# A change to a kernel

A Trainium2 kernel in raw Bass. Each change is traced through the code before it is run; then its result is given, and at the end why.

## The inputs

From the reference program:

~~~python
D_MODEL = 1024
BATCH = 1
SEQ = 256
DEPTH = 1
N_MEM = 256
HEAD_DIM = 64
N_GMLP_GROUPS = 6
N_FOX_HEADS = 6
N_MEM_HEADS = 4
D_GMLP = N_GMLP_GROUPS * HEAD_DIM
D_FOX = N_FOX_HEADS * HEAD_DIM
D_MEMQ = N_MEM_HEADS * HEAD_DIM
D_MIX = D_GMLP + D_FOX + D_MEMQ
D_IN = 2 * D_GMLP + 3 * D_FOX + N_FOX_HEADS + D_MEMQ
CHUNK = 128
Q_BLOCK = 128
D_FF = 4 * D_MODEL
RMS_EPS = 1e-6
NEG_INF = -1e30
DEPTH_2 = 2
N_MIXERS = 2
A_HEADS = 16
A_KV_HEADS = 2
A_HEAD_DIM = 64
WINDOW = 128
BLOCK = 128
NUM_BUCKETS = 32
MAX_DISTANCE = 128
B_HEADS = 16
Q_LORA = 256
KV_LORA = 128
QK_NOPE = 64
QK_ROPE = 32
V_DIM = 64
ROPE_BASE = 10000.0
D_FF_2 = 2816
EPS = 1e-6
NEG = -1e30
N_A_LAYERS = (DEPTH_2 + 1) // 2
N_B_LAYERS = DEPTH_2 // 2
A_IN_COLS = (A_HEADS + 2 * A_KV_HEADS) * A_HEAD_DIM
B_IN_COLS = Q_LORA + KV_LORA + QK_ROPE
_drawn_inputs = setup_inputs
def setup_inputs(seed=0):
    out = dict(first_inputs(seed))
    for name, value in second_inputs(seed + 1).items():
        if name != "x":
            out[name + "_2"] = value
    return out
def setup_inputs(seed=0):
    import zlib
    import numpy as np
    out = dict(_drawn_inputs(seed))
    spreads = {}
    factors = {'norm_mem': 8.0,
     'gmlp_v_norm': 3.056,
     'ffn_norm1_2': 3.314,
     'mix_norm_2': 3.024,
     'ffn_norm2_2': 3.421,
     'a_q_gain_2': 8.0,
     'a_k_gain_2': 8.0,
     'a_sinks_2': 4.31,
     'b_q_norm_2': 8.0,
     'b_kv_norm_2': 5.047,
     'b_q_gain_2': 8.0,
     'b_k_gain_2': 8.0}
    for name, (base, spread) in spreads.items():
        noise = np.random.default_rng([zlib.crc32(name.encode()), seed]).standard_normal(out[name].shape)
        drawn = base * np.exp(spread * noise) if base else spread * noise
        out[name] = __import__('jax').numpy.asarray(drawn.astype(out[name].dtype))
    for name, factor in factors.items():
        out[name] = (out[name] * factor).astype(out[name].dtype)
    return out
~~~

## The kernel

This version passes the check below. Parts that the changes do not touch are left out, as marked.

~~~python
import math
from contextlib import ExitStack
import concourse.bass as bass
from concourse import mybir
F32 = mybir.dt.float32
F32R = mybir.dt.float32r
I32 = mybir.dt.int32
ALU = mybir.AluOpType
ACT = mybir.ActivationFunctionType
AX = mybir.AxisListType
P = 128
TT = 2
TOK = TT * P
# ... lines 14 to 22 left out
def build(nc, i, out):
    blocks = []
    first = {}
# ... lines 26 to 52 left out
        first[stage] = len(blocks)
# ... lines 54 to 69 left out
    if "MB" in STAGES:
        first["b_in"] = len(blocks)
# ... lines 72 to 83 left out
    with ExitStack() as ctx:
# ... lines 85 to 92 left out
        h_both = sb("h_both", [P, KD, 2, TOK], F32R)
        h_hi, h_lo = h_both[:, :, 0, :], h_both[:, :, 1, :]
# ... lines 95 to 98 left out
        act_hi = sb("act_hi", [P, 3, 512], F32R)
        act_lo = sb("act_lo", [P, 3, 512], F32R)
# ... lines 101 to 105 left out
        ident = sb("ident", [P, P])
# ... lines 107 to 113 left out
        ps = ctx.enter_context(nc.psum_tensor("ps", [P, 8, 512], F32))
        landed = [sem(f"landed{s}") for s in range(RAW)]
        hi_ready = sem("hi_ready")
        lo_ready = sem("lo_ready")
        block_used = sem("block_used")
# ... lines 119 to 134 left out
        norm_rstd = sem("norm_rstd")
# ... lines 136 to 159 left out
        def parts(b):
            return view(w_hi, b % RING, shape(b)), view(w_lo, b % RING, shape(b))
        def load(b, source=None, turn=0):
            if b >= RAW:
                nc.sync.wait_ge(lo_ready, b - RAW + 1 + RAW * turn)
# ... lines 165 to 171 left out
        def round_block(b, turn=0):
            if b >= NB:
                return
            if b >= RING:
                nc.scalar.wait_ge(block_used, b - RING + 1 + RAW * turn)
            nc.scalar.wait_ge(landed[b % RAW], 16 * (b // RAW + 1) + 16 * turn)
            n = size(b)
            nc.scalar.copy(w_hi[:, b % RING, 0:n], raw[:, b % RAW, 0:n]).then_inc(hi_ready, 1)
        def split_block(b, turn=0):
            if b >= NB:
                return
            nc.vector.wait_ge(hi_ready, b + 1 + RAW * turn)
            n = size(b)
            nc.vector.tensor_tensor(w_lo[:, b % RING, 0:n], raw[:, b % RAW, 0:n],
                                    w_hi[:, b % RING, 0:n].bitcast(F32), ALU.subtract).then_inc(lo_ready, 1)
        QUARTERS = 4
        def split_quarter(b, quarter):
# ... lines 189 to 191 left out
            cols = slice(quarter * n, (quarter + 1) * n)
            last = nc.vector.tensor_tensor(w_lo[:, b % RING, cols], raw[:, b % RAW, cols],
                                           w_hi[:, b % RING, cols].bitcast(F32), ALU.subtract)
            if quarter == QUARTERS - 1:
                last.then_inc(lo_ready, 1)
        def product(to, still, moving, start, stop):
            nc.tensor.matmul(to, still[0], moving[0], start=start, stop=False, skip_group_check=True)
            nc.tensor.matmul(to, still[0], moving[1], start=False, stop=False, skip_group_check=True)
            return nc.tensor.matmul(to, still[1], moving[0], start=False, stop=stop, skip_group_check=True)
        def features_out(b, to, kn=KD, turn=0, wait_h=None):
            nc.tensor.wait_ge(lo_ready, b + 1 + RAW * turn)
            hi, lo = parts(b)
            k_n, cols = shape(b)
            for f in range(cols // P):
                for k in range(k_n):
                    if wait_h is not None and f == 0 and k % 2 == 0:
                        nc.tensor.wait_ge(h_lo_ready, wait_h + k // 2 + 1)
                    last = product(to(f), (hi[:, k, f * P:(f + 1) * P], lo[:, k, f * P:(f + 1) * P]),
                                   (h_hi[:, k, :], h_lo[:, k, :]), k == 0, k == k_n - 1)
            last.then_inc(block_used, 1)
        def wide_features_out(b, bank, turn=0, wait_h=None):
            nc.tensor.wait_ge(lo_ready, b + 1 + RAW * turn)
            hi, lo = parts(b)
            for f in range(2):
                for k in range(KD):
                    if wait_h is not None and f == 0 and k % 2 == 0:
                        nc.tensor.wait_ge(h_lo_ready, wait_h + k // 2 + 1)
                    nc.tensor.matmul(ps[:, bank + f, :], hi[:, k, f * P:(f + 1) * P], h_both[:, k, :, :].rearrange("p a b -> p (a b)"),
                                     start=k == 0, stop=False, skip_group_check=True)
                    last = nc.tensor.matmul(ps[:, bank + f, 0:TOK], lo[:, k, f * P:(f + 1) * P], h_both[:, k, 0, :],
                                            start=False, stop=k == KD - 1, skip_group_check=True)
            last.then_inc(block_used, 1)
        def sum_halves(to, bank):
            return nc.vector.tensor_reduce(to.rearrange("p (f t) -> p f t", f=2),
                                           ps[:, bank:bank + 2, :].rearrange("p f (h t) -> p f t h", h=2), AX.X, ALU.add)
        def tokens_out(b, to, turn=0, wait_h=None, h0=0, wait_k=None, half_done=None, before=None, half_count=1):
            nc.tensor.wait_ge(lo_ready, b + 1 + RAW * turn)
            hi, lo = parts(b)
            k_n, cols = shape(b)
            order = (1, 0) if wait_k is not None else (0, 1)
            for t in order:
                if before and t == order[1]:
                    before()
                for c in range(0, cols, 512):
                    w = min(512, cols - c)
                    for k in range(k_n):
                        if wait_h is not None and t == order[0] and c == 0 and k % 2 == 0:
                            nc.tensor.wait_ge(h_lo_ready, wait_h + k // 2 + 1)
                        if wait_k is not None and t == order[0] and c == 0:
                            wait_k(k)
                        last = product(to(t, c, w), (h_hi[:, h0 + k, t * P:(t + 1) * P], h_lo[:, h0 + k, t * P:(t + 1) * P]),
                                       (hi[:, k, c:c + w], lo[:, k, c:c + w]), k == 0, k == k_n - 1)
                if half_done and t == 0:
                    last.then_inc(half_done, half_count)
            last.then_inc(block_used, 1)
        def y_bank(r, t):
            return (6, 0)[t] if STAGES[r][0] == "M" else 4 + 2 * t
        def turn_bank(n):
            return 2 if n in (2, 5, 8) else 0
        squares = {"h": 0, "y": 0}
        def junk_free():
            if squares["h"]:
# ... lines 254 to 265 left out
        def rsqrt_pool(to, sums_of, count, done, eps=EPS, negate=False):
            n = sums_of.shape[1]
            pool_then(nc.gpsimd.tensor_scalar(to, sums_of, 1.0 / count, eps, ALU.mult, ALU.add))
            last = nc.gpsimd.tensor_tensor(to, to, halves[:, 0:n], ALU.pow)
            if negate:
                pool_then(last)
                last = nc.gpsimd.tensor_scalar(to, to, -1.0, None, ALU.mult)
            last.then_inc(done, 1)
        def norm_pool(n):
            for t in range(TT):
                c = 2 * n + t
                nc.gpsimd.wait_ge(sumsq_ready, c + 1)
                rsqrt_pool(rstd[:, c:c + 1], sums[:, c:c + 1], D, norm_rstd)
# ... lines 279 to 283 left out
        def norm_vector_diag(n):
            for t in range(TT):
                c = 2 * n + t
                nc.vector.wait_ge(norm_rstd, c + 1)
# ... lines 288 to 292 left out
                nc.vector.tensor_scalar(diag[:, t, :], ident[:, :], rstd[:, c:c + 1], None, ALU.mult).then_inc(diag_ready, 1)
        def norm_tensor_turn(n, source):
            for t in range(TT):
                nc.tensor.wait_ge(diag_ready, 2 * n + t + 1)
                for k in range(KD):
                    col = (k % 2) * TOK + t * P
                    last = nc.tensor.matmul(ps[:, k // 2, col:col + P], source[:, t, k * P:(k + 1) * P], diag[:, t, :],
# ... lines 300 to 304 left out
        def plain_tensor_turn(n):
            for t in range(TT):
                for half in range(2):
                    nc.tensor.wait_ge(x_ready, x_halves(n - 2, t, half))
                    for k in range(4 * half, 4 * half + 4):
                        col = (k % 2) * TOK + t * P
                        last = nc.tensor.transpose(ps[:, turn_bank(n) + k // 2, col:col + P], x[:, t, k * P:(k + 1) * P], ident[:, :])
# ... lines 312 to 315 left out
        FEED = {2: 0, 3: 1, 5: 2, 6: 3, 8: 4}
# ... lines 317 to 321 left out
        row_of_both = row[:, :].unsqueeze(1).to_broadcast([P, 2, TOK])
        def row_vector_diag(n):
            for t in range(TT):
                nc.vector.wait_ge(norm_rstd, 2 * n + t + 1)
                nc.vector.tensor_scalar(y_scale[:, t:t + 1], token_scale(n, t), 0.5, None, ALU.mult)
                last = nc.vector.tensor_scalar(diag[:, t, :], ident[:, :], token_scale(n, t), None, ALU.mult)
            last.then_inc(row_diag_ready, 1)
        def row_tensor(n):
            nc.tensor.wait_ge(row_diag_ready, FEED[n] + 1)
# ... lines 331 to 333 left out
        def row_vector_copy(n):
            nc.vector.wait_ge(row_psum, FEED[n] + 1)
            nc.vector.tensor_copy(row[:, :], ps[:, 4, 0:TOK]).then_inc(row_ready, 1)
            nc.vector.wait_ge(row_ready, FEED[n] + 1)
        def times_row(to, source):
            return nc.vector.tensor_tensor(to.rearrange("p (f t) -> p f t", f=2), source.rearrange("p (f t) -> p f t", f=2),
# ... lines 340 to 342 left out
        def norm_scalar_round(n):
            for j in range(4):
                nc.scalar.wait_ge(h_psum, 4 * n + j + 1)
                for half in range(2):
                    k = 2 * j + half
                    last = nc.scalar.activation(h_hi[:, k, :], ps[:, turn_bank(n) + j, half * TOK:(half + 1) * TOK], ACT.Copy, scale=norm_gain(n, k))
                last.then_inc(h_hi_ready, 1)
        def norm_vector_split(n):
            for j in range(4):
                nc.vector.wait_ge(h_hi_ready, 4 * n + j + 1)
                for half in range(2):
                    k = 2 * j + half
                    last = nc.vector.scalar_tensor_tensor(h_lo[:, k, :], ps[:, turn_bank(n) + j, half * TOK:(half + 1) * TOK], norm_gain(n, k),
                                                          h_hi[:, k, :].bitcast(F32), ALU.mult, ALU.subtract)
# ... lines 357 to 361 left out
        def y_wait(engine, r, t):
            if t == 0:
                engine.wait_ge(y_tile, 2 * r + 1)
            else:
                engine.wait_ge(block_used, y_block(r) + 1)
        def add_scaled(r, scale):
            for t in range(TT):
                for half in range(2):
# ... lines 370 to 373 left out
                    cols = slice(512 * half, 512 * half + 512)
                    nc.vector.scalar_tensor_tensor(x[:, t, cols], ps[:, y_bank(r, t) + half, :], y_scale[:, t:t + 1] if scale is None else scale,
                                                   x[:, t, cols], ALU.mult, ALU.add).then_inc(x_ready, 1)
# ... lines 377 to 383 left out
        def add_normed_vector(r, m):
            nc.vector.wait_ge(post_gain_landed, 16 * (m + 1))
            for t in range(TT):
# ... lines 387 to 391 left out
                for half in range(2):
                    cols = slice(512 * half, 512 * half + 512)
                    nc.vector.scalar_tensor_tensor(x[:, t, cols], xn[:, t, cols], rstd[:, c:c + 1], x[:, t, cols],
# ... lines 395 to 444 left out
        def turn_tensor(pair):
# ... lines 446 to 448 left out
            for h in pair:
                nc.tensor.wait_ge(prob_ready, h.e + 1)
                for s in range(TT):
                    for t in range(s if h.causal else 0, TT):
                        col = s * TOK + t * P - (s * P if h.causal else 0)
                        last = nc.tensor.transpose(ps[:, 2 + h.e % 2, col:col + P], h.weights(t)[:, s * P:(s + 1) * P], ident[:, :])
# ... lines 455 to 483 left out
        def out_rows(r, b, tile, t, begin, end):
            nc.tensor.wait_ge(lo_ready, b + 1)
            hi, lo = parts(b)
            still = h_hi[:, tile, t * P:(t + 1) * P], h_lo[:, tile, t * P:(t + 1) * P]
            for half in range(2):
                cols = slice(half * 512, (half + 1) * 512)
                last = product(ps[:, y_bank(r, t) + half, :], still, (hi[:, tile % 2, cols], lo[:, tile % 2, cols]), begin, end)
# ... lines 491 to 502 left out
        def turned_scalar(h):
# ... lines 504 to 508 left out
            nc.scalar.copy(prob_t[:, e % 2, 0:n], ps[:, 2 + e % 2, 0:n]).then_inc(turned_ready, 1)
        def out_scalar(h):
            nc.scalar.wait_ge(o_psum, h.e + 1)
            nc.scalar.copy(h_hi[:, h.tile, :], ps[:, 4 + h.e // 2 % 2, 0:TOK]).then_inc(o_hi_ready, 1)
# ... lines 513 to 538 left out
        def prob_vector(pair):
            e = pair[0].e
            both = slice(e % 4, e % 4 + 2)
# ... lines 542 to 549 left out
        def out_vector(h):
            pair = h.e // 2
            nc.vector.wait_ge(o_hi_ready, pair + 1)
            nc.vector.tensor_tensor(h_lo[:, h.tile, :], ps[:, 4 + pair % 2, 0:TOK], h_hi[:, h.tile, :].bitcast(F32),
                                    ALU.subtract).then_inc(o_lo_ready, 1)
# ... lines 555 to 611 left out
        PROJ_TO = [km, vm, uv[:, :, 0:256], uv[:, :, 256:512], uv[:, :, 512:768], fqk[:, 0:2, :], fqk[:, 2:4, :],
# ... lines 613 to 631 left out
        table_hi, table_lo = act_lo[:, 0, 0:P], act_lo[:, 0, P:2 * P]
# ... lines 633 to 635 left out
        hot = [act_hi[:, :, :].rearrange("p a b -> p (a b)")[:, 0:PAIRS],
               act_lo[:, :, :].rearrange("p a b -> p (a b)")[:, 2 * P:2 * P + PAIRS]]
# ... lines 638 to 655 left out
        def dist_pool(c):
# ... lines 657 to 660 left out
            query = window[:, 127 + 8 * c:135 + 8 * c].unsqueeze(2).to_broadcast([P, 8, P])
            nc.gpsimd.tensor_tensor(dist.rearrange("p (j u) -> p j u", j=8), query, key, ALU.subtract).then_inc(dist_ready, 1)
# ... lines 663 to 668 left out
        def bias_tensor(c):
# ... lines 670 to 672 left out
            for half in range(2):
                to, marks = ps[:, 2 * (c % 2) + half, :], hot[c % 2][:, half * 512:(half + 1) * 512]
                nc.tensor.matmul(to, table_hi, marks, start=True, stop=False, skip_group_check=True)
                last = nc.tensor.matmul(to, table_lo, marks, start=False, stop=True, skip_group_check=True)
            last.then_inc(bias_psum, 1)
        def bias_scalar(c):
# ... lines 679 to 681 left out
            nc.scalar.copy(staged[c % 2][0:64, :], ps[0:64, 2 * (c % 2):2 * (c % 2) + 2, :].rearrange("p b c -> p (b c)")).then_inc(bias_out, 1)
        neg = sb("neg", [P, P + 1])
        FILLS = 4
        def canvas_fill():
# ... lines 686 to 688 left out
            for f in range(FILLS):
                nc.gpsimd.dma_start(gaps[:, f * n:(f + 1) * n, :],
                                    neg[0:P - 1, :].unsqueeze(1).to_broadcast([P - 1, n, P + 1])).then_inc(canvas_filled, 16)
# ... lines 692 to 730 left out
            return Head(E_A + h, lambda t: qt_a[r:r + HD, h // 2, t * P:(t + 1) * P], lambda n: kt_a[r:r + HD, g, 0:n],
                        lambda s: kva[:, s, P + g * HD:P + (g + 1) * HD],
                        lambda t: bias[:, h % BR, t * P:3 * P if t else P], lambda t: -1.0, h // 2, r, prob_causal, sink=sinks[:, h:h + 1],
                        wait_tensor=lambda: nc.tensor.wait_ge(a_turned_out, 2 + h // 4), minus_sink=minus_sinks[:, h:h + 1],
                        wait_vector=lambda: nc.vector.wait_ge(bias_landed[h % BR], 32 * (h // BR + 1)))
        heads_a = [head_a(h) for h in range(AH)]
        BH, QK = 16, 96
        qb = carve(0, TT, BH * QK)
        kvb = carve(3072, TT, BH * P)
        qk_t = arena[0:QK, 7168:8192].rearrange("p (b c) -> p b c", b=2)
        c_gain = carve(8192, 384)
        flat_act = act[:, :, :].rearrange("p a b -> p (a b)")
        cb = flat_act[:, 0:832].rearrange("p (t c) -> p t c", t=TT)
        cn = arena[:, 9932:10700].rearrange("p (t c) -> p t c", t=TT)
        kc = scratch[:, :].rearrange("p (t h d) -> p t h d", t=TT, h=BH)
        ss_q, ss_k, minus_rs_q, rs_k = (small[:, 32 * n:32 * n + 32] for n in range(4))
        q_sq = [arena[:, 8704:10240], arena[:, 7168:8704]]
        EARLY = 10
        EARLY_KEYS = 8
        def q_at(t, h):
            return t * EARLY + h if h < EARLY else TT * EARLY + t * (BH - EARLY) + h - EARLY
        ss_c, rs_c = sums[:, 48:54], rstd[:, 48:52]
# ... lines 753 to 767 left out
        c_squares = sem("c_squares")
        c_rstd = sem("c_rstd")
        cn_ready = sem("cn_ready")
        c_turned = sem("c_turned")
        c_hi = sem("c_hi")
        c_lo = sem("c_lo")
        up_half = sem("up_half")
        up_scalar = sem("up_scalar")
        up_vector = sem("up_vector")
# ... lines 777 to 796 left out
        def turn_qk_tensor(h):
# ... lines 798 to 805 left out
            for t in range(TT):
                nc.tensor.transpose(ps[0:QK, 6 + h % 2, t * P:(t + 1) * P], qb[:, t, h * QK:(h + 1) * QK], ident[:, :])
                last = nc.tensor.transpose(ps[0:QK, 6 + h % 2, TOK + t * P:TOK + (t + 1) * P], kc[:, t, h, :], ident[:, :])
# ... lines 809 to 817 left out
        def rope_queries(engine, then, tiles, h0, h1, buffers, done):
            for t in tiles:
                q = qb[:, t, :].rearrange("p (h d) -> p h d", h=BH)
                q1, q2 = q[:, h0:h1, HD:HD + 16], q[:, h0:h1, HD + 16:QK]
                a, b = buffers
                def turn(name):
                    return rot[name][:, t, :].unsqueeze(1).to_broadcast([P, h1 - h0, 16])
# ... lines 825 to 828 left out
                engine.tensor_tensor(q1, q1, b, ALU.subtract)
# ... lines 830 to 842 left out
        def hidden_bank(bank):
            return lambda f: ps[:, bank, f * TOK:(f + 1) * TOK]
# ... lines 845 to 848 left out
        def second_product(st, b, s, buf, begin, end, turn=0, per=0):
            nc.tensor.wait_ge(hidden_lo[st], s + 1 + per * turn)
            nc.tensor.wait_ge(lo_ready, b + 1 + RAW * turn)
            hi, lo = parts(b)
            for f, t in ((0, 0), (1, 0), (0, 1), (1, 1)) if end else ((0, 0), (0, 1), (1, 0), (1, 1)):
                c = f * TOK + t * P
                still = act_hi[:, buf, c:c + P], act_lo[:, buf, c:c + P]
                for half in range(2):
                    cols = slice(half * 512, (half + 1) * 512)
                    last = product(ps[:, 4 + 2 * t + half, :], still, (hi[:, f, cols], lo[:, f, cols]),
# ... lines 859 to 861 left out
            last.then_inc(block_used, 1)
        def round_hidden(st, s, buf, down_block, turn=0, per=0):
            nc.scalar.wait_ge(hidden_ready[st], s + 1 + per * turn)
            if down_block is not None:
                nc.scalar.wait_ge(block_used, down_block + 1 + RAW * turn)
            nc.scalar.copy(act_hi[:, buf, :], act[:, buf, :]).then_inc(hidden_hi[st], 1)
        def split_hidden(st, s, buf, turn=0, per=0):
            nc.vector.wait_ge(hidden_hi[st], s + 1 + per * turn)
            nc.vector.tensor_tensor(act_lo[:, buf, :], act[:, buf, :], act_hi[:, buf, :].bitcast(F32),
                                    ALU.subtract).then_inc(hidden_lo[st], 1)
# ... lines 872 to 875 left out
        def relu_tensor(s, turn=0):
# ... lines 877 to 881 left out
            if s == 1:
                nc.tensor.wait_ge(row_ready, FEED[2] + 1)
# ... lines 884 to 887 left out
        def relu_scalar(s, turn=0):
            round_hidden("F0", s, s % 3, b_down(s - 3) if s >= 3 else None, turn, 3)
            if s:
                round_block(b_up(s) + 3, turn)
                round_block(b_up(s) + 4, turn)
            else:
                round_block(b_up(0) + 3)
        def relu_vector(s, turn=0):
            nc.vector.wait_ge(block_used, b_up(s) + 1 + RAW * turn)
# ... lines 897 to 900 left out
            if s:
                split_block(b_up(s) + 3, turn)
            split_hidden("F0", s, s % 3, turn, 3)
            if s < I0 - 1:
                split_block(b_up(s) + (4 if s else 3), turn)
# ... lines 906 to 909 left out
        def relu_load(s, turn=0):
# ... lines 911 to 930 left out
        def swiglu_load(st, s, turn=0):
# ... lines 932 to 936 left out
        def swiglu_tensor(st, n, s, turn=0):
# ... lines 938 to 945 left out
            if s == 1:
                nc.tensor.wait_ge(row_ready, FEED[n] + 1)
            if s:
                second_product(st, b_lower(st, s - 1), s - 1, (s - 1) % 2, s == 1, False, turn, 2)
        def swiglu_scalar(st, s, turn=0):
            round_block(b_gate(st, s) + 3, turn)
            nc.scalar.wait_ge(gate_scaled[st], s + 1 + 2 * turn)
            nc.scalar.activation(tanh_g[:, s % 2, :], gate[:, s % 2, :], ACT.Tanh, scale=0.5).then_inc(tanh_ready[st], 1)
            round_block(b_upper(st, s) + 3, turn)
            round_hidden(st, s, s % 2, b_lower(st, s - 2) if s >= 2 else None, turn, 2)
            if s:
                round_block(b_upper(st, s) + 4, turn)
        def swiglu_vector(st, s, turn=0):
            nc.vector.wait_ge(block_used, b_gate(st, s) + 1 + RAW * turn)
# ... lines 960 to 962 left out
            split_block(b_gate(st, s) + 3, turn)
# ... lines 964 to 966 left out
            nc.vector.wait_ge(block_used, b_upper(st, s) + 1 + RAW * turn)
# ... lines 968 to 972 left out
            split_block(b_upper(st, s) + 3, turn)
            split_hidden(st, s, s % 2, turn, 2)
            if 0 < s < I1 - 1:
                split_block(b_upper(st, s) + 4, turn)
# ... lines 977 to 987 left out
        def _(pool):
            pool_then(nc.gpsimd.memset(ident[:, :], 1.0))
            pool_then(nc.gpsimd.affine_select(out=ident[:, :], in_=ident[:, :], compare_op=ALU.is_equal, fill=0.0,
# ... lines 991 to 1018 left out
            nc.gpsimd.dma_start(decay.rearrange("p h c -> p (h c)"),
                                decays.rearrange("h c -> (h c)").unsqueeze(0).to_broadcast([P, H1 * TOK])).then_inc(decay_landed, 16)
# ... lines 1021 to 1032 left out
            if "MA" in STAGES:
                pool.wait_ge(x_ready, 4)
                nc.gpsimd.dma_start(sinks, i["a_sinks_2"][0:1, :].to_broadcast([P, AH])).then_inc(a_small, 16)
                for r in range(2):
                    rows_of = slice(r * HD, (r + 1) * HD)
# ... lines 1038 to 1057 left out
            if "MB" in STAGES:
# ... lines 1059 to 1066 left out
                pool.wait_ge(c_squares, 2)
                rsqrt_pool(rs_c[:, 2:4], ss_c[:, 2:4], P, c_rstd)
                pool.wait_ge(c_squares, 6)
# ... lines 1070 to 1080 left out
                early = slice(0, TT * EARLY)
                rsqrt_pool(minus_rs_q[:, early], ss_q[:, early], 1, qk_rstd, eps=QK * EPS, negate=True)
                pool.wait_ge(q_sums, 2)
                late = slice(TT * EARLY, TT * BH)
# ... lines 1085 to 1091 left out
        def _(sp):
# ... lines 1093 to 1143 left out
            if "MB" in STAGES:
                for b in range(first["b_in"], first["b_out"] + 4):
# ... lines 1146 to 1154 left out
        def _(scalar):
            norm_scalar_sums(0, mem, lambda e, t: e.wait_ge(mem_landed[t], 16))
            round_block(0)
            scalar.wait_ge(gain_psum, 1)
            nc.scalar.copy(gain_col[:, :], ps[:, 7, 0:GAIN_ROWS]).then_inc(gain_ready, 1)
            scalar.wait_ge(gain_ready, 1)
            norm_scalar_round(0)
            round_block(1)
            norm_scalar_sums(1, x, lambda e, t: e.wait_ge(x_landed, 16))
            round_block(2)
            def project_out(p):
                scalar.wait_ge(block_used, first["kv"] + p + 1)
                to = PROJ_TO[p]
                n = to.shape[2]
                nc.scalar.copy(to, ps[:, 4 + p % 4, :].rearrange("p (a b) -> p a b", a=2)[:, :, 0:n]).then_inc(proj_out, 1)
            for p in range(11):
# ... lines 1171 to 1177 left out
                round_block(p + 3)
                if p == 1:
                    scalar.wait_ge(table_landed, 80)
                    nc.scalar.copy(table_hi, table).then_inc(table_hi_ready, 1)
# ... lines 1182 to 1191 left out
            nc.scalar.copy(ws_t[:, 0:4, :], ps[:, 7, :].rearrange("p (g t) -> p g t", g=4)).then_inc(ws_t_ready, 1)
            nc.scalar.copy(ws_t[:, 4:6, :], ps[:, 5, 0:256].rearrange("p (g t) -> p g t", g=2)).then_inc(ws_t_ready, 1)
            nc.scalar.copy(bs_t, ps[:, 5, 256:262]).then_inc(ws_t_ready, 1)
            scalar.wait_ge(ct_psum, 1)
            nc.scalar.activation(nct, ps[0:6, 4, 0:256], ACT.Copy, scale=-8.0).then_inc(nct_ready, 1)
            def gated_round(n):
                if n == 3:
                    scalar.wait_ge(oa_psum, 1)
                    nc.scalar.copy(h_hi[:, 0:2, :], ps[:, 6, :].rearrange("p (k t) -> p k t", k=2)).then_inc(oa_hi, 1)
                    nc.scalar.copy(h_hi[:, 2, :], ps[:, 7, 0:256]).then_inc(oa_hi, 1)
                if n == 6:
                    round_block(first["out"] + 3)
            attention_scalar(heads_m1, gated_round)
            for b in range(first["out"] + 1, first["out"] + 3):
                round_block(b + 3)
            scalar.wait_ge(canvas_written[1], 32 * CHUNKS)
            def norm_scalar(n, r, late):
# ... lines 1209 to 1213 left out
                round_block(late)
# ... lines 1215 to 1226 left out
            if "MA" in STAGES:
                norm_scalar(4, 2, late_block("F1"))
                def turned_a(p):
# ... lines 1230 to 1233 left out
                    to = qt_a[:, 2 * p - 2:2 * p, :] if p else kt_a[:, :, :]
                    nc.scalar.activation(to, ps[:, A_TURN_BANK[p], :].rearrange("p (k t) -> p k t", k=2), ACT.Copy,
# ... lines 1236 to 1243 left out
                for p in range(5):
                    b = first["a_in"] + p
                    scalar.wait_ge(block_used, b + 1)
                    to = qa[:, :, 256 * p - 256:256 * p] if p else kva
                    if p == 0:
                        scalar.wait_ge(norm_rstd, 10)
                    for t in range(TT):
                        last = nc.scalar.activation(to[:, t, :], ps[:, 4 + p % 4, 256 * t:256 * t + 256], ACT.Copy, scale=token_scale(4, t))
# ... lines 1252 to 1254 left out
                    if p < 4:
                        squares_a(p)
                        round_block(b + 3)
                def late_turned(n):
# ... lines 1259 to 1262 left out
                    if n == 4:
                        round_block(first["a_in"] + 7)
                    if n == 5:
                        turned_a(4)
                    if n == 9:
                        round_block(first["a_out"] + 3)
                attention_scalar(heads_a, late_turned)
                for b in range(first["a_out"] + 1, first["a_out"] + 3):
                    round_block(b + 3)
# ... lines 1272 to 1274 left out
            if "MB" in STAGES:
# ... lines 1276 to 1278 left out
                for p, (kinds, c0, w) in enumerate(((((2, 256, 384), (4, 384, 416)), 256, 160), (((0, 0, 256),), 0, 256))):
                    b = first["b_in"] + p
                    scalar.wait_ge(block_used, b + 1)
                    bank = ps[:, 4 + p, :].rearrange("p (t c) -> p t c", t=TT)
                    if p == 0:
                        scalar.wait_ge(norm_rstd, 16)
                    for t in range(TT):
                        last = nc.scalar.activation(cb[:, t, c0:c0 + w], bank[:, t, 0:w], ACT.Copy, scale=token_scale(7, t))
                    last.then_inc(c_out, 1)
                    for at, begin, end in kinds:
                        for t in range(TT):
                            if t:
                                scalar.wait_ge(c_squares, counted)
# ... lines 1292 to 1310 stand in the diff
                for t in range(TT):
                    if t:
                        scalar.wait_ge(block_used, up + 2)
                    else:
                        scalar.wait_ge(up_half, 2)
                    bank = ps[:, 2 + 2 * t:4 + 2 * t, :].rearrange("p b c -> p (b c)")
                    nc.scalar.copy(qb[:, t, 0:1024], bank).then_inc(up_scalar, 1)
                    nc.scalar.activation(q_sq[t][:, 0:1024], bank, ACT.Square).then_inc(q_squares, 1)
                scalar.wait_ge(block_used, up + 3)
                nc.scalar.copy(qb[:, :, 1024:1536], ps[:, 0:2, :]).then_inc(up_scalar, 1)
                for t in range(TT):
                    nc.scalar.activation(q_sq[t][:, 1024:1536], ps[:, t, :], ACT.Square).then_inc(q_squares, 1)
                round_block(up + 3)
                round_block(up + 4)
# ... lines 1325 to 1328 left out
                round_block(up + 5)
                def next_pair(n):
                    turned_qk_scalar(2 * n + 2)
                    turned_qk_scalar(2 * n + 3)
                    if n == 9:
                        round_block(first["b_out"] + 3)
                attention_scalar(heads_b, next_pair)
                for b in range(first["b_out"] + 1, first["b_out"] + 3):
                    round_block(b + 3)
# ... lines 1338 to 1340 left out
        def _(vector):
# ... lines 1342 to 1357 left out
            split_block(0)
            norm_vector_split(0)
            split_block(1)
            norm_vector_diag(1)
            split_block(2)
# ... lines 1363 to 1390 left out
            for p in range(11):
# ... lines 1392 to 1403 left out
                split_block(p + 3)
                if p == 1:
                    hot_vector(0)
                    vector.wait_ge(table_hi_ready, 1)
                    nc.vector.tensor_tensor(table_lo, table, table_hi.bitcast(F32), ALU.subtract).then_inc(table_ready, 1)
                if p == 2:
                    angles()
                if p == 4:
                    vector.wait_ge(sin_ready, 2)
                    for name, (g, at, by) in {"q1c": (gq, 0, cos), "q2s": (gq, 16, sin), "q2c": (gq, 16, cos), "q1s": (gq, 0, sin),
                                              "k1c": (gk, 0, cos), "k2s": (gk, 16, sin), "k2c": (gk, 16, cos), "k1s": (gk, 0, sin)}.items():
                        last = nc.vector.tensor_tensor(rot[name], by, g[:, HD + at:HD + at + 16].unsqueeze(1).to_broadcast([P, TT, 16]), ALU.mult)
# ... lines 1416 to 1421 left out
                if p == 9:
                    vector.wait_ge(gate_log, 1)
                    nc.vector.tensor_tensor(lf, gmin, ge, ALU.subtract).then_inc(lf_ready, 1)
                    gelu(3)
            def gated_split(n):
                if n == 1:
                    vector.wait_ge(mixed_psum, 1)
                    for t in range(TT):
                        for g in range(G):
                            c = slice(g * HD, (g + 1) * HD)
                            last = nc.vector.scalar_tensor_tensor(oa[:, t, c], ps[:, 6 + t, c], bs_t[:, g:g + 1], uv[:, t, c], ALU.add, ALU.mult)
                    last.then_inc(oa_ready, 1)
                if n == 3:
                    for a, (h, bank) in enumerate(((slice(0, 2), ps[:, 6, :]), (slice(2, 3), ps[:, 7, 0:256]))):
                        vector.wait_ge(oa_hi, a + 1)
                        nc.vector.tensor_tensor(h_lo[:, h, :], bank.rearrange("p (k t) -> p k t", t=TOK), h_hi[:, h, :].bitcast(F32),
                                                ALU.subtract).then_inc(oa_lo, 1)
                if n == 7:
                    split_block(first["out"] + 3)
            attention_vector(heads_m1, gated_split)
            split_block(first["out"] + 4)
# ... lines 1443 to 1448 stand in the diff
                split_block(late)
                if n in FEED:
                    row_vector_copy(n)
            if "F0" in STAGES:
                norm_vector(2, first["out"] + 6)
                relu_steps(vector, relu_vector)
                add_normed_vector(1, 1)
            def late_block(st):
# ... lines 1457 to 1463 left out
            if "MA" in STAGES:
# ... lines 1465 to 1468 left out
                def scale_heads(p):
                    vector.wait_ge(a_rstd, p + 1)
                    for t in range(TT):
                        rs = rs_a[:, 8 * p + 4 * t:8 * p + 4 * t + 4]
                        if p:
                            v = qa[:, t, 256 * p - 256:256 * p].rearrange("p (h d) -> p h d", h=4)
                            last = nc.vector.tensor_tensor(v, v, rs.unsqueeze(2).to_broadcast([P, 4, HD]), ALU.mult)
                        else:
                            for twin in range(2):
                                last = nc.vector.tensor_tensor(kd[:, t, :].rearrange("p (g w d) -> p g w d", g=2, w=2)[:, :, twin, :],
                                                               kva[:, t, 0:P].rearrange("p (g d) -> p g d", g=2),
                                                               rs[:, 0:2].unsqueeze(2).to_broadcast([P, 2, HD]), ALU.mult)
# ... lines 1481 to 1485 left out
                for p in range(4):
                    sums_a(p)
                    split_block(first["a_in"] + p + 3)
                    if p:
                        scale_heads(p - 1)
                def between_a(n):
# ... lines 1492 to 1497 left out
                    if n == 9:
                        split_block(first["a_in"] + 7)
                    if n == 10:
                        split_block(first["a_out"] + 3)
                attention_vector(heads_a, between_a)
                split_block(first["a_out"] + 4)
# ... lines 1504 to 1506 left out
                ffn_vector("F3", 6, 5, late_block("F2"))
            if "MB" in STAGES:
                norm_vector(7, late_block("F3"))
                vector.wait_ge(b_small, 64)
                def latent(n, at, cols):
                    vector.wait_ge(c_rstd, n)
                    vector.wait_ge(c_out, n)
                    for t in range(TT):
                        last = nc.vector.scalar_tensor_tensor(cn[:, t, cols], cb[:, t, cols], rs_c[:, at + t:at + t + 1],
                                                              c_gain[:, cols], ALU.mult, ALU.mult)
                    last.then_inc(cn_ready, 1)
                def split_latent(n, h, bank):
                    vector.wait_ge(c_hi, n)
# ... lines 1520 to 1528 stand in the diff
                nc.vector.tensor_tensor(ks[1], kr[1], rot["k2s"], ALU.mult)
                nc.vector.tensor_tensor(kr[0], kr[0], rot["k1c"], ALU.mult)
# ... lines 1531 to 1537 stand in the diff
                    of = ss_k[:, t * BH:(t + 1) * BH]
                    dve_then(nc.vector.tensor_reduce(of, kc[:, t, :, 0:HD], AX.X, ALU.add))
                    nc.vector.tensor_scalar(of, of, ss_c[:, 4 + t:5 + t], None, ALU.add).then_inc(k_sums, 1)
                def whole_keys(t, h0, h1):
                    vector.wait_ge(qk_rstd, t + 1)
                    if t == 0:
                        vector.wait_ge(up_scalar, 1)
                    else:
                        vector.wait_ge(up_vector, 1)
                    rs = rs_k[:, t * BH + h0:t * BH + h1].unsqueeze(2)
                    nc.vector.tensor_tensor(kc[:, t, h0:h1, 0:HD], kvb[:, t, :].rearrange("p (h c) -> p h c", h=BH)[:, h0:h1, 0:HD],
                                            rs.to_broadcast([P, h1 - h0, HD]), ALU.mult)
                    nc.vector.tensor_tensor(kc[:, t, h0:h1, HD:QK], cb[:, t, 384:416].unsqueeze(1).to_broadcast([P, h1 - h0, 32]),
                                            rs.to_broadcast([P, h1 - h0, 32]), ALU.mult).then_inc(kc_ready, 1)
                def query_sums(t, h0, h1):
# ... lines 1553 to 1561 stand in the diff
                query_sums(0, 0, EARLY)
                whole_keys(1, 0, EARLY_KEYS)
                vector.wait_ge(up_scalar, 3)
                vector.wait_ge(q_squares, 2)
                n = EARLY * 16
                rope_queries(nc.vector, dve_then, (1,), 0, EARLY,
                             [flat_act[:, 1024 + a:1024 + a + n].rearrange("p (h c) -> p h c", c=16) for a in (0, n)], q_roped)
                query_sums(1, 0, EARLY).then_inc(q_sums, 1)
                vector.wait_ge(q_squares, 4)
# ... lines 1571 to 1573 left out
                def between_vector(n):
                    if n < TT:
                        whole_keys(n, EARLY_KEYS, BH)
                    if 2 <= n < 8:
                        for q in (2 * n - 4, 2 * n - 3):
                            split_quarter(up + 3 + q // QUARTERS, q % QUARTERS)
                    if n == 10:
                        split_block(first["b_out"] + 3)
                attention_vector(heads_b, between_vector)
                split_block(first["b_out"] + 4)
# ... lines 1584 to 1587 left out
        def _(tensor):
            tensor.wait_ge(tables_ready, 1)
            tensor.wait_ge(gain_landed, 16 * len(gain_sources))
            nc.tensor.transpose(ps[:, 7, 0:GAIN_ROWS], gain_rows[:, :], ident[0:GAIN_ROWS, 0:GAIN_ROWS]).then_inc(gain_psum, 1)
            norm_tensor_turn(0, mem)
            def project(p):
# ... lines 1594 to 1599 left out
                else:
                    tokens_out(b, lambda t, c, w: ps[:, 4 + p % 4, t * TOK + c:t * TOK + c + w], wait_h=wait_h)
# ... lines 1602 to 1614 left out
            for g in range(G):
                nc.tensor.transpose(ps[:, 7 - g // 4 * 2, g % 4 * P:(g % 4 + 1) * P], ws[:, g, :], ident[:, :])
            nc.tensor.transpose(ps[:, 5, 256:262], bs, ident[0:6, 0:6]).then_inc(ws_psum, 1)
# ... lines 1618 to 1622 left out
            def gated_turn(n):
# ... lines 1624 to 1632 left out
                if n == 2:
                    tensor.wait_ge(oa_ready, 1)
                    for k in range(3):
                        for t in range(TT):
                            last = nc.tensor.transpose(ps[:, 6 + k // 2, k % 2 * TOK + t * P:k % 2 * TOK + (t + 1) * P],
                                                       oa[:, t, k * P:(k + 1) * P], ident[:, :])
# ... lines 1639 to 1642 left out
            def early_rows_m1(n):
# ... lines 1644 to 1647 left out
                if n == 5:
                    tensor.wait_ge(negmax_ready, E_A)
                    out_m1(0, 1)
                    out_m1(1, 1).then_inc(block_used, 1)
# ... lines 1652 to 1657 left out
            out_m1(7, 1).then_inc(block_used, 1)
# ... lines 1659 to 1663 left out
            last.then_inc(block_used, 1)
# ... lines 1665 to 1670 left out
            last.then_inc(block_used, 1)
            def out_pair(stage, pair, t):
# ... lines 1673 to 1675 left out
                if pair % 2 and t == TT - 1:
                    last.then_inc(block_used, 1)
# ... lines 1678 to 1691 left out
            if "MA" in STAGES:
                plain_tensor_turn(4)
                def turn_a(p):
# ... lines 1695 to 1697 left out
                    for k in range(2):
                        for t in range(TT):
                            c = k * P
                            source = qa[:, t, 256 * (p - 1) + c:256 * (p - 1) + c + P] if p else kd[:, t, c:c + P]
                            last = nc.tensor.transpose(ps[:, A_TURN_BANK[p], k * TOK + t * P:k * TOK + (t + 1) * P], source, ident[:, :])
                    last.then_inc(a_turned, 1)
                for p in range(5):
                    if p >= 4:
                        tensor.wait_ge(a_squares, p - 3)
                    tokens_out(first["a_in"] + p, lambda t, c, w: ps[:, 4 + p % 4, t * TOK + c:t * TOK + c + w],
                               wait_h=16 if p == 0 else None, before=(lambda: scores_tensor(heads_a[0:2])) if p == 4 else None)
# ... lines 1709 to 1730 left out
                        out_pair("a_out", 3, 0)
                        out_pair("a_out", 3, 1)
                        out_pair("a_out", 4, 0)
                        out_pair("a_out", 4, 1)
                attention_tensor(heads_a, late_turns, early_rows_a, begun=1)
                late_rows("a_out")
            if "F2" in STAGES:
                ffn_tensor("F2", 5)
# ... lines 1739 to 1761 stand in the diff
                tensor.wait_ge(q_squares, 4)
                tensor.wait_ge(kc_ready, 2)
                tensor.wait_ge(q_roped_first, 1)
                tensor.wait_ge(q_roped, 1)
                turn_qk_tensor(0)
                turn_qk_tensor(1)
                def next_pair(n):
                    turn_qk_tensor(2 * n + 2)
                    turn_qk_tensor(2 * n + 3)
                def early_rows_b(n):
                    if n == 7:
# ... lines 1773 to 1810 left out
~~~

## The check

Each version is built for the chip and then run in the instruction-level simulator with its race detector on. The run must end, and the outputs must be finite and agree with the reference within bounds. A version can fail by a data race, a semaphore race, a deadlock, NaN or inf, wrong values, a read of memory that it has not written, or a refusal by the build. The simulator fills memory that was never written with NaN and refuses most reads of bytes that still belong to an earlier tile.

## Change 1, to the kernel above

~~~diff
--- before.py
+++ after.py
@@ -1292,19 +1292,20 @@
                             counted += 1
                             nc.scalar.activation(junk[:, begin:end], bank[:, t, begin - c0:end - c0], ACT.Square, scale=token_scale(7, t),
                                                  accum_out=ss_c[:, at + t:at + t + 1]).then_inc(c_squares, 1)
-                    if p:
+                    if p == 0:
+                        round_block(b + 3)
                         scalar.wait_ge(c_turned, 1)
                         nc.scalar.copy(h_hi[:, 2, :], ps[:, 7, 0:TOK]).then_inc(c_hi, 1)
-                    round_block(b + 3)
                 up = first["b_up"]
                 def heads_of(ap):
                     return ap.rearrange("p (h c) -> p h c", h=BH)[:, :, 0:HD]
                 scalar.wait_ge(up_half, 1)
                 bank = ps[:, 0:4, :].rearrange("p b c -> p (b c)")
                 nc.scalar.copy(kvb[:, 0, :], bank).then_inc(up_scalar, 1)
+                scalar.wait_ge(c_turned, 2)
+                nc.scalar.copy(h_hi[:, 0:2, :], ps[:, 7, :].rearrange("p (k t) -> p k t", k=2)).then_inc(c_hi, 1)
                 nc.scalar.activation(kc[:, 0, :, 0:HD], heads_of(bank), ACT.Square).then_inc(k_squares, 1)
-                scalar.wait_ge(c_turned, 2)
-                nc.scalar.copy(h_hi[:, 0:2, :], ps[:, 0, :].rearrange("p (k t) -> p k t", k=2)).then_inc(c_hi, 1)
+                round_block(first["b_in"] + 4)
                 scalar.wait_ge(up_vector, 1)
                 scalar.wait_ge(c_squares, 6)
                 nc.scalar.activation(kc[:, 1, :, 0:HD], heads_of(kvb[:, 1, :]), ACT.Square).then_inc(k_squares, 1)
@@ -1443,6 +1444,8 @@
             add_normed_vector(0, 0)
             def norm_vector(n, late):
                 norm_vector_split(n)
+                if n not in FEED:
+                    vector.wait_ge(norm_rstd, 2 * n + 2)
                 split_block(late - 1)
                 if n in FEED:
                     row_vector_diag(n)
@@ -1520,9 +1523,8 @@
                     nc.vector.tensor_tensor(h_lo[:, h, :], bank.rearrange("p (k t) -> p k t", t=TOK), h_hi[:, h, :].bitcast(F32),
                                             ALU.subtract).then_inc(c_lo, 1)
                 latent(1, 2, slice(256, 384))
+                split_latent(1, slice(2, 3), ps[:, 7, 0:TOK])
                 split_block(first["b_in"] + 3)
-                split_latent(1, slice(2, 3), ps[:, 7, 0:TOK])
-                latent(2, 0, slice(0, 256))
                 kr = [cb[:, :, 384 + 16 * n:400 + 16 * n] for n in range(2)]
                 ks = [flat_act[:, 832 + 32 * n:864 + 32 * n].rearrange("p (t c) -> p t c", t=TT) for n in range(2)]
                 nc.vector.tensor_tensor(ks[0], kr[0], rot["k1s"], ALU.mult)
@@ -1531,7 +1533,8 @@
                 dve_then(nc.vector.tensor_tensor(kr[1], kr[1], rot["k2c"], ALU.mult))
                 nc.vector.tensor_tensor(kr[0], kr[0], ks[1], ALU.subtract)
                 dve_then(nc.vector.tensor_tensor(kr[1], kr[1], ks[0], ALU.add))
-                split_block(first["b_in"] + 4)
+                latent(2, 0, slice(0, 256))
+                split_latent(2, slice(0, 2), ps[:, 7, :])
                 up = first["b_up"]
                 def key_sums(t):
                     vector.wait_ge(k_squares, t + 1)
@@ -1553,9 +1556,9 @@
                     return nc.vector.tensor_reduce(ss_q[:, q_at(t, h0):q_at(t, h0) + h1 - h0],
                                                    q_sq[t][:, h0 * QK:h1 * QK].rearrange("p (h d) -> p h d", d=QK), AX.X, ALU.add)
                 key_sums(0)
-                split_latent(2, slice(0, 2), ps[:, 0, :])
                 vector.wait_ge(block_used, up + 1)
                 nc.vector.tensor_copy(kvb[:, 1, :], ps[:, 4:8, :].rearrange("p b c -> p (b c)")).then_inc(up_vector, 1)
+                split_block(first["b_in"] + 4)
                 key_sums(1)
                 whole_keys(0, 0, EARLY_KEYS)
                 vector.wait_ge(q_squares, 1)
@@ -1739,23 +1742,35 @@
                 ffn_tensor("F3", 6)
             if "MB" in STAGES:
                 plain_tensor_turn(7)
-                for p in range(2):
-                    tokens_out(first["b_in"] + p, lambda t, c, w: ps[:, 4 + p, t * TOK + c:t * TOK + c + w],
-                               wait_h=28 if p == 0 else None)
-                def turn_latent(n, chunks, bank):
+                def turn_latent(n, chunks):
                     tensor.wait_ge(cn_ready, n)
                     for k in chunks:
                         for t in range(TT):
                             col = (k - chunks[0]) * TOK + t * P
-                            last = nc.tensor.transpose(ps[:, bank, col:col + P], cn[:, t, k * P:(k + 1) * P], ident[:, :])
+                            last = nc.tensor.transpose(ps[:, 7, col:col + P], cn[:, t, k * P:(k + 1) * P], ident[:, :])
                     last.then_inc(c_turned, 1)
-                    tensor.wait_ge(c_lo, n)
+                for p in range(2):
+                    tokens_out(first["b_in"] + p, lambda t, c, w: ps[:, 4 + p, t * TOK + c:t * TOK + c + w],
+                               wait_h=28 if p == 0 else None, before=(lambda: turn_latent(1, [2])) if p else None)
                 up = first["b_up"]
-                turn_latent(1, [2], 7)
-                tokens_out(up, lambda t, c, w: ps[:, 4 * t + c // 512, 0:w], h0=2, half_done=up_half,
-                           before=lambda: tensor.wait_ge(c_squares, 6))
+                def keys_values(t, c):
+                    hi, lo = parts(up)
+                    cols = slice(512 * c, 512 * c + 512)
+                    return product(ps[:, 4 * t + c, :], (h_hi[:, 2, t * P:(t + 1) * P], h_lo[:, 2, t * P:(t + 1) * P]),
+                                   (hi[:, 0, cols], lo[:, 0, cols]), True, True)
+                tensor.wait_ge(c_lo, 1)
+                tensor.wait_ge(lo_ready, up + 1)
+                for c in range(4):
+                    last = keys_values(0, c)
+                last.then_inc(up_half, 1)
+                tensor.wait_ge(c_squares, 6)
+                keys_values(1, 0)
+                keys_values(1, 1)
+                turn_latent(2, [0, 1])
+                keys_values(1, 2)
+                tensor.wait_ge(c_lo, 2)
+                keys_values(1, 3).then_inc(block_used, 1)
                 tensor.wait_ge(k_squares, 1)
-                turn_latent(2, [0, 1], 0)
                 tokens_out(up + 1, lambda t, c, w: ps[:, 2 + 2 * t + c // 512, 0:w], half_done=up_half,
                            before=lambda: tensor.wait_ge(up_vector, 1))
                 tokens_out(up + 2, lambda t, c, w: ps[:, t, 0:w])
~~~

### Trace

1. Hunks in order.
 - Scalar, `b_in` loop: `if p:` becomes `if p == 0:`, holding `round_block(b + 3)`, the wait on `c_turned` 1 and the copy of bank 7 into `h_hi[:, 2, :]`. The round for p = 1 leaves the loop.
 - Scalar, after it: the `c_turned` 2 wait and the copy into `h_hi[:, 0:2, :]` come before the `k_squares` activation and read bank 7 instead of bank 0. `round_block(first["b_in"] + 4)` follows.
 - Vector, `norm_vector`: new wait on `norm_rstd` for n not in FEED.
 - Vector, latents: `split_latent(1)` moves before `split_block(b_in + 3)`. `latent(2)` and `split_latent(2)` move after the key rotation and use bank 7. `split_block(b_in + 4)` moves after the `kvb[:, 1]` copy.
 - Tensor: `turn_latent` always uses bank 7 and no longer waits on `c_lo`. Its first call becomes the `before` of `tokens_out` for p = 1. The `up` product is unrolled as `keys_values`, with `turn_latent(2)` between its matmuls.

2. Scalar p = 0. Write B for `first["b_in"]`. The first wait is `scalar.wait_ge(block_used, b + 1)` with b = B, so the tensor engine has finished block B only. Next come the two latent copies (`c_out` 1) and the squares for `kinds` (2, 256, 384) and (4, 384, 416), bringing `c_squares` to 4. Then come `round_block(B + 3)`, the wait on `c_turned` 1, and the write of `h_hi[:, 2, :]`, all 256 tokens. In the removed version this copy ran at p = 1, after `block_used` reached B + 2, so that wait no longer precedes the write.

3. Who else uses `h_hi[:, 2, :]` then? The tensor engine runs `tokens_out(B + 1, ..., before=turn_latent(1, [2]))`. With `wait_k` None, `order` is (0, 1). All of t = 0 is issued first. At t = 1, `before()` runs: it waits on `cn_ready` 1, issues two transposes into bank 7 columns 0:128 and 128:256, and the last increments `c_turned` to 1.
 After that come the t = 1 products, with stationary operands `h_hi[:, h0 + k, t * P:(t + 1) * P]` and `h_lo` likewise. With h0 = 0 these are `h_hi[:, k, 128:256]`.

4. Does k reach 2? `k_n` comes from `shape(b)`, whose body is left out. The `b_in` block multiplies the gain-scaled residual of 1024 features, which `norm_scalar_round` writes for k = 0 to 7 (j = 0 to 3, half = 0, 1). D_MODEL is 1024, and the p = 0 and p = 1 columns are 160 and 256, which sum to B_IN_COLS = 256 + 128 + 32 = 416. The split is therefore by columns and each block contracts all 1024 rows: `k_n` is 8. At t = 1 the trips are k = 0 (three matmuls), k = 1 (three), k = 2 (three that read `h_hi[:, 2, 128:256]` and `h_lo[:, 2, 128:256]`), and so on to k = 7.

5. Is the scalar write ordered after those k = 2 reads? The last thing the scalar engine waits for is `c_turned` 1, raised by a transpose that precedes the t = 1 matmuls in the tensor queue. The Trainium skill's PSUM page says an engine-attached increment fires at that instruction's completion, so it says nothing of later matmuls.
 The wait inside `round_block(B + 3)` is `block_used` B + 4 - RING. RING's value is not printed. Reaching B + 2 would need RING = 2, and that reading needs a test.

6. Test of RING = 2. The scalar engine would then wait for `block_used` B + 2 before its `c_turned` wait, and the copy would be ordered. `round_block` for block p + 3 in the projection loop follows `project_out(p)`-style waits on block p, meaning block p's slot is freed for block p + 3; the startup also rounds blocks 0, 1 and 2 before the projection loop. In that startup `round_block(2)` with RING = 2 would wait on `block_used` 1. The scalar issues it after `norm_scalar_sums(1, ...)`. The pattern of rounding b + 3 right after block b is used, everywhere in the file, fits three slots.
 With RING = 3 the wait is `block_used` B + 1, already met. A larger RING waits for less still.

7. So the write of `h_hi[:, 2, :]` and the t = 1, k = 2 reads have no edge between them. The write follows `c_turned` 1; the reads follow the same transpose in the tensor queue. The only signal after the reads is `last.then_inc(block_used, 1)` to B + 2, which the scalar takes at p = 1, after the copy. This is a write after read without order, on every schedule.

8. The same holds on the vector engine. `split_latent(1, slice(2, 3), ps[:, 7, 0:TOK])` waits on `c_hi` 1 and writes `h_lo[:, 2, :]`. Its preceding `latent(1)` waits only on `c_rstd` 1 and `c_out` 1. No wait there covers the k = 2 reads of `h_lo` either.

9. Does the program stall before reaching this? `cn_ready` 1 needs `c_out` 1 and `c_rstd` 1, which GpSimd raises after `c_squares` 2; `c_out` 1 and `c_squares` 2 come from the scalar at p = 0 before it blocks on `c_turned`. The tensor at p = 1 needs `lo_ready` B + 2, from blocks split in and before `norm_vector(7, ...)`; `late_block` is left out. The added `norm_rstd` wait is 16 for n = 7 and 10 for n = 4, the same values the scalar waits for at p = 0. No cycle shows.

10. Bank 7 at the second turn. `turn_latent(2)` follows `c_lo` 1, so the reads of the first turn by scalar and vector are finished. `keys_values(1, 3)` writes bank 7 only after `c_lo` 2, when both reads of the second turn are finished. This use of the bank is closed by those two waits.

11. The other reuse of `h_hi`. The copy into `h_hi[:, 0:2, :]` waits on `c_turned` 2, whose transposes follow every p = 1 matmul in the queue, and MATMULs complete in program order by the tensor engine page. `keys_values` reads tile 2 only. That copy is safe.

12. Banks 4 and 5. `keys_values(1, 0)` and `(1, 1)` write them after `c_squares` 6, when the scalar has read both latent banks. Banks 0 to 3 are filled by t = 0 before `up_half` 1, and the scalar's read waits for it. `tokens_out(up + 1)` writes banks 2 and 3 after `k_squares` 1. These close.

13. Weighing. The tile-2 slot of `h_hi` and `h_lo` is overwritten while the second half of block B + 1 still reads it, with no semaphore between. The race detector should report it; values could also be wrong, but the detector meets the unordered access first. The forecast is a data race in the latent projection.

Verdict before the run: it fails with a data race (chance of passing: 4 in 100).

### Result

The version failed with a data race.

~~~text
RaceCondition: Single-core race (core 0)
WRITE(h_both) without proper synchronization with prior op READ(h_both) which is PE instruction #5500, but this WRITE is only synchronized with PE instructions through #5492.
Prior Instruction I-8671 :  PE Matmult out=[dt.float32@ps_set+2816:[[4096, 128], [1, 256]]] in=[dt.float32r@w_lo_set+512:[[6144, 128], [1, 256]], dt.float32r@h_both_set+1152:[[4096, 128], [1, 128]]] start_tensor_calc=False stop_tensor_calc=False tile_size=(128, 128) tile_position=(0, 0) 
Current Instruction I-2020 : ACT TensorCopy wait:S[c_turned]>=1 out=[dt.float32r@h_both_set+1024:[[4096, 128], [1, 256]]] in=[dt.float32@ps_set+3584:[[4096, 128], [1, 256]]]  update:S[c_hi]++1
~~~

## Trying a fix

Step 7 found it. Offset 1152 is `h_hi[:, 2, 128:256]`; PE #5500 is the k = 2 product with `w_lo`. I-2020 starts at 1024 and, through `c_turned` 1, covers PE only to #5492. A `block_used` wait supplies the missing edge and keeps the early turn.

~~~diff
--- before.py
+++ after.py
@@ -1296,4 +1296,5 @@
                         round_block(b + 3)
                         scalar.wait_ge(c_turned, 1)
+                        scalar.wait_ge(block_used, b + 2)
                         nc.scalar.copy(h_hi[:, 2, :], ps[:, 7, 0:TOK]).then_inc(c_hi, 1)
                 up = first["b_up"]
~~~

At p = 0, `b + 2` is signalled by the last matmul of the second `b_in` block, behind every read of tile 2. The vector write of `h_lo` follows `c_hi` 1 and inherits that order. The tensor engine needs neither `c_hi` nor `c_lo` to finish that block, so no cycle appears. The remaining risk is a hidden fault in the later latent or key steps, whose printed waits close on recount. Chance of passing: 88 in 100.

The patched version passed the check.

The pass confirms that the added `block_used` wait closes the reported race and that no second fault shows in the check; the patched version was not run on a chip. It cures the fault, and `c_hi` 1 carries the order on to the `h_lo` write. The wait also covers the block's later products, so the copy gives up its overlap with them, while the early transposes stay. The `c_turned` 1 wait is now redundant.

## Why change 1 failed

The rule is the message's: a write by one engine must be synchronized with another engine's prior read of the same bytes. The Trainium skill's architecture page calls unsynchronized access by independent engines a real hazard, so results on a chip can be wrong too; the effect there was not run. Before the change, the copy under `if p:` stood behind the p = 1 wait for `block_used`, which covered these reads.

The trace in hindsight. The forecast was right, and steps 3, 4 and 5 decided it. Step 7 is false in "The only signal after the reads": `up_half` and the second `c_turned` increment also follow them on the tensor queue; `block_used` is merely the first, and all reach ACT after the copy. Steps 4 and 6 rested on left-out lines. The message confirms that step 4's contraction reaches k = 2, and the reported race refutes the ordering that RING = 2 would give. Step 6's "everywhere in the file" is false: `round_block(up + 3)` stands behind `scalar.wait_ge(block_used, up + 3)`, two blocks after block `up` is used. Step 8's missing edge for `h_lo` follows from the printed waits; the message names only the write of `h_hi`.

To carry over. When a semaphore increment is moved into the middle of an engine's sequence, check whether the engine it releases overwrites an operand that the later instructions of that sequence still read; a copy moved ahead of its `block_used` wait loses that cover and needs another order after those reads.
